# A change to a kernel

A Trainium2 kernel in Tile. Each change is traced through the code before it is run; then its result is given, and at the end why.

## The inputs

From the reference program:

~~~python
D_MODEL = 1024
BATCH = 1
SEQ = 512
DEPTH = 2
CHUNK = 64
N_A = max(1, DEPTH // 2)
N_B = DEPTH - N_A
GDN_HEADS = 8
GDN_HEAD_DIM = 128
GDN_WIDTH = GDN_HEADS * GDN_HEAD_DIM
CONV_WIDTH = 4
SB_HEADS = 16
SB_HEAD_DIM = 64
SB_WIDTH = SB_HEADS * SB_HEAD_DIM
Q_BLOCK = 128
EPS = 1e-6
DEPTH_2 = 1
ATT_HEADS = 16
ATT_KV_HEADS = 2
ATT_HEAD_DIM = 64
WINDOW = 128
ROPE_DIM = ATT_HEAD_DIM // 4
ROPE_THETA = 500000.0
ML_HEADS = 8
ML_QK_DIM = 64
ML_V_DIM = 128
ML_CHUNK = 64
GATE_CAP = 15.0
PEER_HEADS = 8
PEER_KEY_DIM = 128
N_KEYS = 128
N_EXPERTS = N_KEYS * N_KEYS
PEER_TOPK = 16
PEER_TOKEN_BLOCK = 128
ATT_Q_W = ATT_HEADS * ATT_HEAD_DIM
ATT_KV_W = ATT_KV_HEADS * ATT_HEAD_DIM
ML_QK_W = ML_HEADS * ML_QK_DIM
ML_V_W = ML_HEADS * ML_V_DIM
IN_SPLITS = (ATT_Q_W, ATT_KV_W, ATT_KV_W, ML_QK_W, ML_QK_W, ML_V_W, ML_HEADS, ML_HEADS, ML_V_W, D_MODEL, D_MODEL)
IN_WIDTH = ATT_Q_W + 2 * ATT_KV_W + 2 * ML_QK_W + 2 * ML_V_W + 2 * ML_HEADS + 2 * D_MODEL
def setup_inputs(seed=0):
    out = dict(first_inputs(seed))
    for name, value in second_inputs(seed + 1).items():
        if name != "x":
            out[name + "_2"] = value
    return out
def setup_inputs(seed=0):
    import zlib
    import numpy as np
    out = dict(_drawn_inputs(seed))
    spreads = {}
    factors = {'norm_g': 3.134,
     'o_gain_a': 4.105,
     'kv_norm_g': 5.047,
     'b_ada_kv': 3.674,
     'k_gain': 8.0,
     'q_gain_b': 8.0,
     'ml_i_bias_2': 64.0,
     'q_norm_gain_2': 37.782,
     'k_norm_gain_2': 33.661,
     'attn_sinks_2': 64.0,
     'ml_out_norm_gain_2': 30.4,
     'norm1_gain_2': 2.878,
     'norm2_gain_2': 8.0}
    for name, (base, spread) in spreads.items():
        noise = np.random.default_rng([zlib.crc32(name.encode()), seed]).standard_normal(out[name].shape)
        drawn = base * np.exp(spread * noise) if base else spread * noise
        out[name] = __import__('jax').numpy.asarray(drawn.astype(out[name].dtype))
    for name, factor in factors.items():
        out[name] = (out[name] * factor).astype(out[name].dtype)
    return out
~~~

## The kernel

This version passes the check below. Parts that the changes do not touch are left out, as marked.

~~~python
import math
from contextlib import ExitStack, contextmanager
import numpy as np
import concourse.bass as bass
import concourse.tile as tile
from concourse import mybir
from concourse._compat import with_exitstack
F32 = mybir.dt.float32
F32R = mybir.dt.float32r
I32 = mybir.dt.int32
U32 = mybir.dt.uint32
BF16 = mybir.dt.bfloat16
# ... lines 13 to 15 left out
P = 128
T = 512
D = 1024
KC = D // P
NT = T // P
EPS = 1e-6
NEG = -float(2.0 ** 100)
CONST = {n: i for i, n in enumerate((
    "id", "one", "bd", "nui", "sbm", "dcm", "str", "lv0", "lv1", "lv2", "lv3", "lv4", "lv5", "lv0t",
    "wp", "wc", "sel"))}
def run(steps, n=10 ** 6):
    for _ in range(n):
        if next(steps, run) is run:
            break
def weave(main, fill, n):
    owed = 0.0
    for _ in main:
# ... lines 33 to 35 left out
class Net:
    def __init__(self, ctx, tc, a, dump=None):
        self.ctx, self.tc, self.nc, self.a = ctx, tc, tc.nc, a
        self._dump = dump
        self.const = ctx.enter_context(tc.tile_pool(name="const", bufs=1))
        self.xp = ctx.enter_context(tc.tile_pool(name="xp", bufs=1))
# ... lines 42 to 48 stand in the diff
    def dump(self, name, ap):
        if self._dump and name in self._dump:
            self.nc.sync.dma_start(self._dump[name], ap)
    def ring(self, blocks, raw, split, part=KC):
        self.wstack.close()
        self.blocks, self.part = blocks, part
        self.uid += 1
        self.wr = self.wstack.enter_context(self.tc.tile_pool(name=f"wr{self.uid}", bufs=raw, side="right"))
        self.ws = self.wstack.enter_context(self.tc.tile_pool(name=f"ws{self.uid}", bufs=split, side="right"))
    def pj(self):
        if self.spare:
            tag = self.spare.pop(0)
            if tag != "pj":
                return self.pg(tag)
        self.uid += 1
        return self.ps.tile([P, 512], F32, tag="pj", name=f"pj{self.uid}")
    def psum(self, stack, **bufs):
        self.uid += 1
        self.pp = stack.enter_context(self.tc.tile_pool(name=f"pp{self.uid}", bufs=1, space=bass.MemoryType.PSUM))
        self.pbufs = bufs
        self.tag = next(iter(bufs))
    def pg(self, tag=None):
        self.uid += 1
        tag = tag or self.tag
        return self.pp.tile([P, 512], F32, tag=tag, name=f"{tag}{self.uid}", bufs=self.pbufs[tag])
    def load_const(self, pool, names, dtype=F32):
        nc = self.nc
        out = []
        for n in names:
            t = pool.tile([P, P], F32, name=f"c_{n}")
            nc.sync.dma_start(t, self.a["consts"][CONST[n]])
            if dtype is not F32:
                tr = pool.tile([P, P], dtype, name=f"cr_{n}")
                nc.vector.tensor_copy(tr, t)
                t = tr
            out.append(t)
        return out
    def split(self, h, l, src, ea=None, eb=None):
        nc = self.nc
        if ea is None:
            nc.scalar.activation(h, src, AF.Copy)
        else:
            ea.tensor_copy(h, src)
        return (eb or nc.vector).tensor_tensor(l, src, h.bitcast(F32), op=ALU.subtract)
    def mm3(self, out, lh, ll, rh, rl, start, stop):
        mm = self.nc.tensor.matmul
        mm(out, lh, rh, start=start, stop=False)
        mm(out, lh, rl, start=False, stop=False)
        mm(out, ll, rh, start=False, stop=stop)
    def colsum(self, out, sq, n, first=True, last=True):
        for i in range(NT):
            self.nc.tensor.matmul(out[:, i:i + 1], sq[:, i * P:(i + 1) * P], self.ones[:, :1], start=first and i == 0,
                                  stop=last, skip_group_check=True)
    def rsqrt(self, pool, src, shape, scale, name, bufs=None):
        nc = self.nc
# ... lines 104 to 110 stand in the diff
        for i in range(NT):
            self.nc.tensor.transpose(p[:, i * P:(i + 1) * P], cols[:, i:i + 1].to_broadcast([P, P]), self.ident)
        return p
    def setup(self):
        nc, a, const = self.nc, self.a, self.const
        self.cols = const.tile([P, a["cols"].shape[1]], F32, name="cols")
        nc.scalar.dma_start(self.cols, a["cols"])
        self.mhalf = const.tile([P, 32], F32, name="mhalf")
        nc.gpsimd.memset(self.mhalf, -0.5)
        self.ident, self.ones, sel = self.load_const(const, ("id", "one", "sel"))
        self.selr = const.tile([P, 16], F32R, name="selr")
        nc.vector.tensor_copy(self.selr, sel[:, :16])
    def col(self, name, i=0, n=None):
        o, w = COLS[name]
        if n is None:
            return self.cols[:, o:o + w]
        return self.cols[:, o + i:o + i + n]
    def xtile(self, name):
        return self.xp.tile([P, KC, T], F32, tag="x", name=name)
    def ada_setup(self, pool, tp):
        nc = self.nc
        c = pool.tile([P, D], F32, name="c_rep")
        nc.sync.dma_start(c, self.a["c"].to_broadcast([P, D]))
        t = tp.tile([P, D], F32, tag="ada", name="c_tanh")
        nc.scalar.activation(t, c, AF.Tanh, scale=0.5)
# ... lines 136 to 138 left out
    def ada(self, pool, w, j, bias, out, off=False):
        nc = self.nc
        self.uid += 1
        raw = pool.tile([P, D], F32, tag="ada", name=f"ada{self.uid}")
        nc.sync.dma_start(raw, w[j])
# ... lines 144 to 150 left out
    def rstd(self, pool, xT, name, psum=None):
        nc = self.nc
        v, self.rms = self.rms, None
        if v is None:
            sums = [None, None]
            for k in range(KC):
                sq = pool.tile([P, T], F32, tag="sq", name=f"sq_{name}{k}", bufs=KC if name == "l0" else 3)
                sums[k % 2] = self.square(xT[:, k], sq, sums[k % 2], nc.gpsimd if k % 2 else nc.vector)
            v = self.mean(sums, name)
        return self.rows_of(v, psum)
    def square(self, x, sq, before, eng):
        self.nc.scalar.activation(sq, x, AF.Square)
        if before is not None:
            eng.tensor_tensor(sq, sq, before, op=ALU.add)
        return sq
    def mean(self, sq, name):
        p = self.pj()
        for n, s in enumerate(sq):
            self.colsum(p, s, 1, n == 0, n == len(sq) - 1)
# ... lines 170 to 185 stand in the diff
        n = len(bb.instructions)
        yield
        last = None
        for i in list(bb.instructions)[n:]:
            if i.engine == mybir.EngineType.PE:
                if last is not None:
# ... lines 192 to 194 left out
    def wtile(self, w, j0, n=2, ks=slice(0, KC)):
        nc = self.nc
        self.uid += 1
        raws = []
        for j in range(n):
            raw = self.wr.tile([P, KC, P], F32, tag="raw", name=f"wr{self.uid}_{j}")
# ... lines 201 to 209 stand in the diff
                o = slice(fs.start - f * self.part, fs.stop - f * self.part)
                for j, raw in enumerate(raws):
                    self.split(wh[:, j, o], wl[:, j, o], raw[:, fs], eb=nc.gpsimd if self.uid % 9 else nc.vector)
                parts[f] = wh, wl
            wh, wl = parts[f]
            return wh[:, :n, k % self.part], wl[:, :n, k % self.part]
        return at
    def proj_T(self, w, j0, nblk, act, cb, ks=slice(0, KC)):
        run(self.proj_steps(w, j0, nblk, act, cb, ks))
    def proj_steps(self, w, j0, nblk, act, cb, ks=slice(0, KC)):
        H, L = act
        for g in range(0, nblk, self.blocks):
# ... lines 222 to 226 left out
            for j in range(n):
                p = self.pj()
                for k in range(ks.start, ks.stop):
                    wh, wl = at(k)
                    self.mm3(p, wh[:, j], wl[:, j], H[:, k], L[:, k], k == ks.start, k == ks.stop - 1)
# ... lines 232 to 238 left out
    def proj_tok_steps(self, w, j0, nblk, act, cb):
        H, L = act
        for g in range(0, nblk, 2):
            n = min(2, nblk - g)
            at = self.wtile(w, j0 + g, n)
            for i2 in range(0, NT, 2):
                p = self.pj()[:, :2 * n * P].rearrange("p (i c) -> p i c", i=2)
                for i in range(2):
                    tt = slice((i2 + i) * P, (i2 + i + 1) * P)
                    for k in range(KC):
                        self.mm3(p[:, i].rearrange("p (j c) -> p j c", j=n), H[:, k, tt], L[:, k, tt], *at(k), k == 0, k == KC - 1)
# ... lines 250 to 252 left out
    def proj_small(self, w16, act, cb):
        H, L = act
        p = self.pg()
        for i in range(NT):
            for k in range(KC):
# ... lines 258 to 264 stand in the diff
            src = x_in(j) if first else held.pop(j)
            out = x_out[:, j] if last else src
            if gate is None:
                nc.vector.tensor_tensor(out, src, p, op=ALU.add)
            else:
# ... lines 270 to 280 stand in the diff
    for name, w in widths:
        COLS[name] = (o, w)
        o += w
    return o
# ... lines 285 to 287 left out
              ("alog", 1), ("dtb", 1), ("mib", 1), ("mfb", 1), ("sink", 16), ("invf", 8)])
class Gdn(Net):
    SPARE_SB, SPARE_2, SPARE_P = "pj pj l l", "pj pj l l", "pj pj s m"
    RAW, SB_, PART = 3, 3, 2
# ... lines 292 to 298 stand in the diff
        nc, tc, a = self.nc, self.tc, self.a
        H_, DH = 8, 128
        self.mods = self.const.tile([P, 64], F32, name="mods")
        m = lambda o, n=8: self.mods[:, o:o + n]
        self.mod0, self.mod1, self.modk = m(0, 24), m(24, 24), m(48, 16)
        with ExitStack() as st:
            self.ring(1, self.RAW, self.SB_, self.PART)
            self.psum(st, n=2, v0=1, v1=1, s0=1, s1=1)
            hp = st.enter_context(tc.tile_pool(name="g_h", bufs=1))
            rw = st.enter_context(tc.tile_pool(name="g_rows", bufs=1))
            ap = st.enter_context(tc.tile_pool(name="g_ada", bufs=2))
            ac = st.enter_context(tc.tile_pool(name="g_adac", bufs=1))
# ... lines 311 to 314 left out
            rts = ExitStack()
            rt = rts.enter_context(tc.tile_pool(name="g_rt", bufs=1))
            with tc.tile_pool(name="g_t", bufs=2) as tmp, tc.tile_pool(name="g_ada0", bufs=self.A0) as ap0:
                xT = self.xtile("x0")
# ... lines 319 to 323 left out
                w16 = [tmp.tile([P, KC, 40], dt, name=f"w16{n}", bufs=1) for n, dt in (("", F32), ("h", F32R), ("l", F32R))]
# ... lines 325 to 327 left out
                parts = {}
                for k in range(KC):
                    if k % 2 == 0:
                        for cb, (p, raw) in first.items():
                            nc.sync.dma_start(raw[:, k:k + 2], w[cb][:, k:k + 2])
                        if k == 0:
                            nc.sync.dma_start(w16[0], a["w16_a"])
                            self.split(w16[1], w16[2], w16[0])
                    for j in (8 + k, k):
                        self.ada(ap0, a["w_ada"][0], j, self.col("b_ada", j, 1), self.mod0[:, j:j + 1], j in self.OFF)()
                    nc.vector.scalar_tensor_tensor(sc[:, k:k + 1], self.mod0[:, 8 + k:9 + k], 1.0, self.col("norm_g", k, 1),
                                                   op0=ALU.add, op1=ALU.mult)
                    self.modnorm_block(tmp, xT, r, sc, self.mod0[:, :8], hH, hL, "l0", k)
                    for cb, (p, raw) in first.items():
                        if k % 2 == 0:
                            parts[cb] = [tmp.tile([P, 2, P], F32R, tag=f"w0{s}", name=f"w0{s}{cb}_{k}", bufs=self.WB) for s in "hl"]
                            self.split(*parts[cb], raw[:, k:k + 2], eb=nc.gpsimd)
                        wh, wl = parts[cb]
                        self.mm3(p, wh[:, k % 2], wl[:, k % 2], hH[:, k], hL[:, k], k == 0, k == KC - 1)
                    self.mm3(pba[:40], w16[1][:, k], w16[2][:, k], hH[:, k], hL[:, k], k == 0, k == KC - 1)
                first = {cb: p for cb, (p, _) in first.items()}
# ... lines 349 to 354 stand in the diff
            dtb = self.col("dtb")[:8]
            nea = rw.tile([8, 1], F32, name="nea")
            nc.scalar.activation(nea, self.col("alog")[:8], AF.Exp)
            nc.scalar.activation(t1, pa, AF.Abs, bias=dtb)
            nc.scalar.activation(t1, t1, AF.Exp, scale=-1.0)
            nc.scalar.activation(t1, t1, AF.Ln, bias=1.0)
            nc.vector.tensor_scalar(t2, pa, dtb, 0.0, op0=ALU.add, op1=ALU.max)
            nc.vector.tensor_tensor(t1, t1, t2, op=ALU.add)
# ... lines 363 to 366 left out
            nc.scalar.activation(t2, G, AF.Exp)
            Gc = G.rearrange("p (n c) -> p n c", c=64)
            nc.vector.tensor_tensor(kd.rearrange("p (n c) -> p n c", c=64), Gc[:, :, 63:64].to_broadcast([8, 8, 64]), Gc,
                                    op=ALU.subtract)
            nc.scalar.activation(kd, kd, AF.Exp)
            nc.scalar.activation(beta, pb, AF.Tanh, scale=0.5)
# ... lines 373 to 385 left out
            self.hs = st.enter_context(tc.tile_pool(name="g_hs", bufs=1))
# ... lines 387 to 408 left out
            late = [(w_, j0 + j, bias[:, j:j + 1], o[:, j:j + 1]) for w_, j0, n, bias, o in (
# ... lines 410 to 438 left out
            while late or came:
                if came:
                    came.pop(0)()
                if late:
                    came.append(self.ada(ap, *late.pop(0), len(late) % self.LV != 0))
            oH = hp.tile([P, KC, T], F32R, tag="hH", name="oH")
            oL = hp.tile([P, KC, T], F32R, tag="hL", name="oL")
            for k in range(KC):
                self.split(oH[:, k], oL[:, k], oT[:, k])
            x1 = {}
            def x_in(j):
                t = hd.tile([P, T], F32, tag="y", name=f"xi{j}", bufs=self.YB) if j < self.YB else \
                    hd.tile([P, T], F32, tag="z", name=f"xi{j}", bufs=4)
                nc.scalar.dma_start(t, a["xT"][j * P:(j + 1) * P, :])
                return t
            class Out:
                def __getitem__(_, at):
# ... lines 456 to 462 stand in the diff
    def rep(self, j, rr):
        p = self.pg()
        self.nc.tensor.matmul(p, self.selr[:, j:j + 1].to_broadcast([P, P]), rr, start=True, stop=True)
        return p
    def gdn_head(self, hd, h, q, k, v, z, gcol, rows, oT):
        nc = self.nc
        dcm, strm, lvs, lv0t = self.masks
        mm = nc.tensor.matmul
        self.tag = "n"
        new = lambda tag, shape, bufs=1: hd.tile([P] + shape, F32, tag=tag, name=f"{tag}{h}", bufs=bufs)
        late = lambda tag, shape, bufs=1: self.hs.tile([P] + shape, F32, tag=tag, name=f"{tag}{h}", bufs=bufs)
        v4 = lambda t: t.rearrange("p (i c) -> p i c", i=NT)
        cols = late("cols", [4, NT], 4)
        rk, bk, kwc, rq = (cols[:, n] for n in range(4))
        ss = new("kss", [NT], 2)
        sq = new("sq", [T], 2)
        pk = self.pg()
        for i in range(NT):
            nc.tensor.transpose(pk[:, i * P:(i + 1) * P], k[:, i * P:(i + 1) * P], self.ident)
# ... lines 482 to 494 left out
        sq = new("sq", [T], 2)
# ... lines 496 to 503 left out
        A, B = late("A", [NT, P], 3), new("B", [NT, P], 2)
# ... lines 505 to 508 left out
        nc.gpsimd.tensor_tensor(B, A, strm.unsqueeze(1).to_broadcast([P, NT, P]), op=ALU.mult)
# ... lines 510 to 527 left out
        nc.vector.tensor_tensor(vb, v4(p), rk.unsqueeze(2).to_broadcast([P, NT, P]), op=ALU.mult)
# ... lines 529 to 538 left out
        nc.vector.tensor_tensor(X, bc(self.ident), X, op=ALU.subtract)
        nc.vector.tensor_tensor(XT, bc(self.ident), XT, op=ALU.subtract)
# ... lines 541 to 596 left out
        for _ in range(2):
# ... lines 598 to 600 left out
        nc.gpsimd.tensor_tensor(o, o, r.unsqueeze(2).to_broadcast([P, NT, P]), op=ALU.mult)
# ... lines 602 to 605 left out
class Sb(Gdn):
    def headnorm(self, pool, name, gain, out, after=None, swap=None):
# ... lines 608 to 624 left out
        def turn(g, n):
            for j in range(n):
                for which in (0, 1)[:1 if swap is None else 2]:
                    pT = self.pg(self.TT)
                    for t2 in range(0, NT, 2):
                        src = xs[t2][:, :, 2 * j:2 * j + 2]
                        if which:
                            sw = pool.tile([P, 2, 2, 64], F32, tag="nsw", name=f"nsw_{name}{g}_{t2}")
                            for e in range(2):
                                nc.gpsimd.tensor_copy(sw[:, :, e], src[:, :, 1 - e])
                            src = sw
                        for i in range(2):
                            t0 = (t2 + i) * P
                            nc.tensor.transpose(pT[:, t0:t0 + P], src[:, i].rearrange("p a b -> p (a b)"), self.ident)
                    nc.scalar.activation(swap if which else out(g + j), pT, AF.Copy, scale=gain)
        return cb
    def sb(self, x1):
        nc, tc, a = self.nc, self.tc, self.a
        with ExitStack() as st:
            self.ring(2, self.R1, *self.S1)
            self.psum(st, l=6)
            self.TT = "l"
            hp = st.enter_context(tc.tile_pool(name="s_h", bufs=1))
            kv = st.enter_context(tc.tile_pool(name="s_kv", bufs=1))
            wk = st.enter_context(tc.tile_pool(name="s_wk", bufs=2))
            big = lambda tag, name: hp.tile([P, KC, T], F32R, tag=tag, name=name)
            kH, kL, hH, hL = big("kH", "kH"), big("kL", "kL"), big("hH1", "hH1"), big("hL1", "hL1")
            idr, sbm, nui = self.load_const(kv, ("id", "sbm", "nui"), F32R)
            nones = kv.tile([P, P], F32R, name="nones")
            nc.vector.tensor_scalar(nones, self.ones, -1.0, None, op0=ALU.mult)
            r = self.rstd(wk, x1, "l1")
            tc.keep_in_program_order(nc.scalar.preload_act_table_set("natural_log_exp_and_others"))
            sk, sc = kv.tile([P, KC], F32, name="sck"), kv.tile([P, KC], F32, name="sc1")
            nc.vector.scalar_tensor_tensor(sk, self.modk[:, 8:16], 1.0, self.col("kv_norm_g"), op0=ALU.add, op1=ALU.mult)
            nc.vector.scalar_tensor_tensor(sc, self.mod1[:, 8:16], 1.0, self.col("norm_g", 8, 8), op0=ALU.add, op1=ALU.mult)
            qg = kv.tile([P, 1], F32, name="qg8")
            nc.vector.tensor_scalar(qg, self.col("q_gain"), 0.125, None, op0=ALU.mult)
            self.spare = self.SPARE_SB.split()
            self.modnorm(wk, x1, r, sk, self.modk[:, :8], kH, kL, "lk", "q1", 4)
            self.modnorm(wk, x1, r, sc, self.mod1[:, :8], hH, hL, "l1", "q1", 4)
            kT = kv.tile([P, KC, T], F32, name="kT")
            v = kv.tile([P, NT, D], F32, name="v")
# ... lines 667 to 669 left out
            oH, oL = big("kH", "oH1"), big("kL", "oL1")
            z = {}
            def silu_z(j, p):
                t = z[j] = wk.tile([P, T], F32, tag="z1", name=f"z1_{j}", bufs=3)
                nc.vector.tensor_scalar(t, p, -80.0, None, op0=ALU.max)
                nc.scalar.activation(t, t, AF.Exp, scale=-1.0)
                nc.scalar.activation(t, t, AF.Ln, bias=1.0)
                nc.scalar.activation(t, t, AF.Exp, scale=-1.0)
# ... lines 678 to 681 left out
                return q[j]
            for j2 in range(0, 8, 2):
                self.proj_tok(a["w_in_b"], j2, 2, (hH, hL), self.headnorm(wk, f"q{j2}", qg, lambda j: query(j2 + j)))
                self.proj_T(a["w_in_b"], 8 + j2, 2, (hH, hL), lambda j, p: silu_z(j2 + j, p))
                for j in (j2, j2 + 1):
# ... lines 687 to 693 stand in the diff
    def sb_pair(self, wk, j, kT, qT, v, idr, sbm, nui, nones):
        nc = self.nc
        mm = nc.tensor.matmul
        half = [slice(e * 64, e * 64 + 64) for e in range(2)]
        names = ("b0", "b1", "c0", "c1", "a0", "a1")
        bank = {n: self.pg()[:, :256 if n < "d" and n > "c" else T] for n in names}
# ... lines 700 to 703 left out
        with self.in_order():
            for e, b in order:
                mm(reg(bank, e, b), kT[half[e], b * P:(b + 1) * P], qT[half[e], b * P:],
                   start=b != 3, stop=False, skip_group_check=True)
        for e, b in order:
            mm(reg(bank, e, b)[:, :P], idr, sbm, start=False, stop=True, skip_group_check=True)
        sH, sL, wt = {}, {}, {}
        new = lambda tag, n, dt=F32, bufs=1: wk.tile([P, bank[n].shape[1]], dt, tag=tag, name=f"{tag}_{n}_{j}", bufs=bufs)
# ... lines 712 to 719 left out
        for n in names:
            e = int(n[1])
            for b in {"a": (0,), "b": (1, 3), "c": (2,)}[n[0]]:
                for b2 in range(b, NT):
                    m = nui if b2 == b else nones
                    R = reg(bank, e, b)[:, (b2 - b) * P:]
                    for s in (sH, sL):
                        mm(R, m, reg(s, e, b2), start=False, stop=True, skip_group_check=True)
            wt[n] = wk.tile([P, bank[n].shape[1]], F32, tag="spc" if n[0] == "c" else "sp", name=f"wt{n}_{j}",
                            bufs=2 if n[0] == "c" else self.SP)
            nc.scalar.activation(wt[n], bank[n], AF.Exp)
        po = self.pg()
        with self.in_order():
            for b in range(NT):
                for e in range(2):
                    h = 2 * j + e
                    mm(po[half[e], b * P:], v[:, b, h * 64:(h + 1) * 64], reg(wt, e, b), start=b == 0, stop=b == NT - 1)
        return po
TWO_PI_1, TWO_PI_2, TWO_PI_3 = 6.28125, 0.0019350051879882812, 3.019916050561733e-07
ROUND = 1.5 * 2.0 ** 23
# ... lines 740 to 746 stand in the diff
        nc.sync.dma_start(pi, self.a["pos"])
        pf = pool.tile([P, NT], F32, name="pos_f")
        nc.vector.tensor_copy(pf, pi)
        ang = pool.tile([P, NT, 8], F32, name="ang")
        nc.vector.tensor_tensor(ang, pf.unsqueeze(2).to_broadcast([P, NT, 8]),
                                self.col("invf").unsqueeze(1).to_broadcast([P, NT, 8]), op=ALU.mult)
# ... lines 753 to 759 stand in the diff
            if quarter:
                nc.vector.tensor_scalar(k, k, quarter, None, op0=ALU.subtract)
            src = ang
            for c in (TWO_PI_1, TWO_PI_2, TWO_PI_3):
                nc.vector.scalar_tensor_tensor(r, k, -c, src, op0=ALU.mult, op1=ALU.add)
                src = r
            nc.vector.tensor_scalar(r, r, 3.1415925, -3.1415925, op0=ALU.min, op1=ALU.max)
            nc.scalar.activation(r, r, AF.Sin)
            out.append(r)
        return out
    def rope(self, pool, cos, sin, gain, w):
        nc = self.nc
        def after(x, i2):
            g = gain.unsqueeze(1).unsqueeze(1).to_broadcast([P, 2, w, 64])
            nc.gpsimd.tensor_tensor(x, x, g, op=ALU.mult)
            c = cos[:, i2:i2 + 2].unsqueeze(2).to_broadcast([P, 2, w, 8])
            s = sin[:, i2:i2 + 2].unsqueeze(2).to_broadcast([P, 2, w, 8])
            t = pool.tile([P, 4, 2, w, 8], F32, tag=f"rope{w}", name="rope_t")
            x1, x2 = x[:, :, :, 0:8], x[:, :, :, 8:16]
            for k, (u, v) in enumerate(((x1, c), (x2, s), (x2, c), (x1, s))):
                nc.vector.tensor_tensor(t[:, k], u, v, op=ALU.mult)
            nc.vector.tensor_tensor(x1, t[:, 0], t[:, 1], op=ALU.subtract)
            nc.vector.tensor_tensor(x2, t[:, 2], t[:, 3], op=ALU.add)
        return after
    def window_logits(self, wk, j, t2, qT, kTx, wmask, idr):
        nc = self.nc
        mm = nc.tensor.matmul
        kv = j // 4
        sink = self.col("sink", 2 * j, 2).unsqueeze(1).to_broadcast([P, 2, 2])
        small = lambda n: wk.tile([P, 2, 2], F32, tag=n, name=f"{n}{j}_{t2}", bufs=3)
        mx, den, sm = small("mx"), small("den"), small("sm")
        lg = [self.pg("l").rearrange("p (i s) -> p i s", i=2) for e in range(2)]
        for e in range(2):
            for i in range(2):
                mm(lg[e][:, i], idr, wmask[t2 + i > 0], start=i == 0, stop=False, skip_group_check=True)
        for i in range(2):
            tb = t2 + i
            n = P if tb == 0 else 2 * P
            for e in range(2):
                pr = slice(e * 64, e * 64 + 64)
                mm(lg[e][:, i, 2 * P - n:], qT[pr, tb * P:(tb + 1) * P], kTx[e == kv][pr, (tb + 1) * P - n:(tb + 1) * P],
                   start=False, stop=i == 1, skip_group_check=True)
        for e in range(2):
            nc.vector.tensor_reduce(mx[:, :, e], lg[e], axis=AX.X, op=ALU.max)
        nc.vector.tensor_tensor(mx, mx, sink, op=ALU.max)
        nc.vector.tensor_tensor(den, sink, mx, op=ALU.subtract)
        nc.vector.tensor_scalar(mx, mx, -1.0, None, op0=ALU.mult)
        nc.scalar.activation(den, den, AF.Exp)
        Pm = [wk.tile([P, 2, 2 * P], F32, tag="Pm", name=f"Pm{j}_{t2}_{e}", bufs=4) for e in range(2)]
        for e in range(2):
            for i in range(2):
                nc.scalar.activation(Pm[e][:, i], lg[e][:, i], AF.Exp, bias=mx[:, i, e:e + 1], accum_out=sm[:, i, e:e + 1])
        nc.vector.tensor_tensor(den, den, sm, op=ALU.add)
        nc.vector.reciprocal(den, den)
        for e in range(2):
            for i in range(2):
                n = min(t2 + i + 1, 2)
# ... lines 817 to 830 left out
    def window_values(self, j, t2, po, PT, v):
        mm = self.nc.tensor.matmul
        kv = j // 4
# ... lines 834 to 841 left out
    def window_steps(self, wk, q, kTx, v, wmask, idr, aH, aL):
        units = [(j, t2) for j in range(8) for t2 in range(0, NT, 2)]
        Pm, po = {}, None
        for n in range(-1, len(units)):
            if n + 1 < len(units):
                j, t2 = units[n + 1]
                Pm[n + 1] = self.window_logits(wk, j, t2, q[j], kTx, wmask, idr)
# ... lines 849 to 851 left out
            j, t2 = units[n]
            PT = []
            for e in range(2):
                PT.append(self.window_turn(wk, j, t2, e, Pm[n]))
                yield
            if t2 == 0:
                po = self.pg("l")
            self.window_values(j, t2, po, PT, v)
            if t2:
                self.split(aH[:, j], aL[:, j], po)
            yield
    def gate_rows(self, rows, rw, tmp, act, out):
# ... lines 864 to 870 stand in the diff
        pi, pf = p[0:8], p[32:40]
        rt = rw
        rest = [rows[:8, k] for k in range(KC)]
        row = lambda n, w=T: rest.pop() if w == T else rt.tile([8, w], F32, name=f"m_{n}")
        bias = rt.tile([8, 2], F32, name="m_bias")
        nc.vector.tensor_scalar(bias[:, 0:1], self.col("mib")[:8], 1.0 / 15, None, op0=ALU.mult)
        nc.vector.tensor_scalar(bias[:, 1:2], self.col("mfb")[:8], 1.0 / 15, None, op0=ALU.mult)
        av, f, t, b, M = row("a"), row("f"), row("t"), row("b"), row("M")
        nc.scalar.activation(av, pi, AF.Tanh, bias=bias[:, 0:1], scale=1.0 / 15)
        nc.scalar.activation(f, pf, AF.Tanh, bias=bias[:, 1:2], scale=1.0 / 15)
        nc.vector.tensor_scalar(f, f, 15.0, None, op0=ALU.mult)
        nc.scalar.activation(t, f, AF.Abs)
        nc.scalar.activation(t, t, AF.Exp, scale=-1.0)
        nc.scalar.activation(t, t, AF.Ln, bias=1.0)
        nc.vector.scalar_tensor_tensor(f, f, 0.0, t, op0=ALU.min, op1=ALU.subtract)
# ... lines 886 to 910 left out
        nc.scalar.activation(b, b, AF.Exp, scale=-2.0)
# ... lines 912 to 928 left out
    def mlstm_pair(self, wk, j, qT, kT, mv, gcol, rr, selp, dcm, mo, hH, hL):
        nc = self.nc
        mm = nc.tensor.matmul
# ... lines 932 to 1012 left out
    def second(self, x):
        nc, tc, a = self.nc, self.tc, self.a
        w = a["w_in"]
        with ExitStack() as st:
            hp = st.enter_context(tc.tile_pool(name="c_h", bufs=1))
            ct = st.enter_context(tc.tile_pool(name="c_c", bufs=1))
# ... lines 1019 to 1021 left out
            mix = big("mix", "mix", F32)
            aH, aL = big("aH", "aH"), big("aL", "aL")
            dcm, = self.load_const(ct, ("dcm",))
            rw = st.enter_context(tc.tile_pool(name="m_rw", bufs=1))
            self.ring(2, 2, *self.S2)
            qk = st.enter_context(tc.tile_pool(name="m_qk", bufs=2))
            t = {}
            def mqk(j2):
                def keep(name, j, p, scale):
                    t[name, j] = qk.tile([P, T], F32, tag=name, name=f"{name}{j}")
                    nc.scalar.activation(t[name, j], p, AF.Copy, scale=scale)
                yield from self.proj_steps(w, 10 + j2, 2, act, lambda j, p: keep("mq", j2 + j, p, 1.0))
                yield from self.proj_steps(w, 14 + j2, 2, act, lambda j, p: keep("mk", j2 + j, p, 0.125))
            with ExitStack() as s1:
                self.TT = "l"
# ... lines 1037 to 1050 stand in the diff
                kT, kTs = c1.tile([P, T], F32, name="kT2"), c1.tile([P, T], F32, name="kTs2")
                v = c1.tile([P, NT, P], F32, name="v2")
                knorm = self.headnorm(wk, "ak", 1.0, lambda j: kT, self.rope(wk, cos, sin, self.col("kn"), 2), kTs)
                def kvcb(g, n, i2, p):
                    nc.vector.tensor_copy(v[:, i2:i2 + 2], p[:, :, P:])
# ... lines 1056 to 1061 left out
                def gates(c0, out, n0=0, n=KC):
                    def gate(j, p):
                        g = out(j)
                        nc.scalar.activation(g, p, AF.Tanh, scale=0.5)
                        nc.vector.tensor_scalar(g, g, 0.5, 0.5, op0=ALU.mult, op1=ALU.add)
                    return self.proj_steps(w, c0 + n0, n, act, lambda j, p: gate(n0 + j, p))
# ... lines 1068 to 1099 left out
            with ExitStack() as s2:
# ... lines 1101 to 1103 left out
                wk = s2.enter_context(tc.tile_pool(name="m_wk", bufs=2))
# ... lines 1105 to 1115 left out
                    g[j] = gp.tile([P, T], F32, tag="gate", name=f"gate{j}")
# ... lines 1117 to 1129 left out
                def branch(j, p):
                    nc.vector.tensor_tensor(g[j], g[j], p, op=ALU.mult)
                    nc.gpsimd.tensor_tensor(mix[:, j], mix[:, j], g[j], op=ALU.add)
                self.proj_T(a["w_branch_mlstm"], 0, 8, (mH, mL), branch)
            self.dump("mix", mix)
# ... lines 1135 to 1141 stand in the diff
    NH, K = 8, 16
    TG = 16
    JG = 8
    LAG = 4
    SPL = 0.25
    RATE_1 = 1.25
    PICK, BUILD = 0.125, 0.1667
    def peer(self, x, out, dense, sparse):
        nc, tc, a = self.nc, self.tc, self.a
        NH, K = self.NH, self.K
# ... lines 1152 to 1154 left out
        with ExitStack() as st:
            self.ring(2, 3, *self.S3)
            c = st.enter_context(tc.tile_pool(name="p_c", bufs=1))
            dram = st.enter_context(tc.tile_pool(name="p_dram", bufs=1, space=bass.MemoryType.DRAM))
            sx = ExitStack()
# ... lines 1160 to 1172 left out
            qT = s1.enter_context(tc.tile_pool(name="p_q", bufs=1)).tile([P, NH, T], F32, name="pqT")
            with tc.tile_pool(name="p_t", bufs=2) as tmp:
# ... lines 1175 to 1183 left out
            self.raw = st.enter_context(tc.tile_pool(name="p_raw", bufs=3, side="right"))
# ... lines 1185 to 1187 left out
            wk = s1.enter_context(tc.tile_pool(name="p_wk", bufs=1))
# ... lines 1189 to 1206 left out
            gate, d1, d2 = self.peer_pick(wk, i0, qT, keys, small)
# ... lines 1208 to 1216 left out
            for i in dense:
                gate, d1, d2 = self.peer_pick(wk, i, qT, keys, small)
# ... lines 1219 to 1226 left out
            self.combine(st, x, dense, i0, G, out, wait)
# ... lines 1228 to 1235 left out
    def peer_pick(self, wk, i, qT, keys, small):
        nc = self.nc
        NH, K = self.NH, self.K
# ... lines 1239 to 1261 left out
        gate = new("gate", [NH, K], bufs=2)
# ... lines 1263 to 1265 left out
        nc.vector.tensor_reduce(sm, gate, axis=AX.X, op=ALU.add)
        nc.vector.reciprocal(sm, sm)
        nc.vector.tensor_tensor(gate, gate, sm.unsqueeze(2).to_broadcast([P, NH, K]), op=ALU.mult)
# ... lines 1269 to 1298 left out
    def gate_matrix(self, wk, dram, i, gate, d1, d2, count):
# ... lines 1300 to 1307 left out
        for tg in range(P // TG):
            stage = wk.tile([P, P, TG], F32, tag="stage", name=f"stage{i}_{tg}", bufs=2)
            for t8 in range(0, TG, 8):
                self.fill(self.BUILD / 16)
                tt = slice(tg * TG + t8, tg * TG + t8 + 8)
                one = wk.tile([P, 8, P], F32, tag="one", name=f"one{i}_{tg}_{t8}", bufs=2)
# ... lines 1314 to 1331 left out
        for _ in range(n):
# ... lines 1333 to 1348 left out
    def table(self, name, j, eb, raw=None):
        h = self.tab.tile([P, KC * P], F32R, tag="th", name=f"{name}h{j}")
        l = self.tab.tile([P, KC * P], F32R, tag="tl", name=f"{name}l{j}")
        raw = (self.raw if raw is None else raw).tile([P, KC * P], F32, tag="raw", name=f"{name}r{j}")
        self.nc.sync.dma_start(raw, self.a[f"peer_{name}_j"][j])
        return h, l, self.split(h, l, raw, eb=eb)
    def activations(self, j, N, eb):
        wh, wl, ins = self.table("down", j, eb)
# ... lines 1357 to 1363 left out
    def combine(self, st, x, dense, i0, G, out, wait):
        nc, tc = self.nc, self.tc
        mm = nc.tensor.matmul
        JG, TG, ND = self.JG, self.TG, len(dense)
        N = ND * P
        wk = st.enter_context(tc.tile_pool(name="p_k", bufs=2))
        more = st.enter_context(tc.tile_pool(name="p_raw2", bufs=3, reuse_waits="tile"))
        banks = lambda name, bufs: st.enter_context(
            tc.tile_pool(name=name, bufs=bufs, space=bass.MemoryType.PSUM, reuse_waits="tile"))
# ... lines 1373 to 1410 left out
            o = self.raw.tile([P, D], F32, tag="raw", name=f"o{i}")
# ... lines 1412 to 1422 left out
def consts():
# ... lines 1424 to 1426 left out
    NEG = -float(2.0 ** 100)
# ... lines 1428 to 1441 left out
    sel = np.zeros((128, 128))
    for j in range(8):
        sel[j, j] = sel[32 + j, j] = sel[64 + j, 8 + j] = sel[96 + j, 8 + j] = 1.0
# ... lines 1445 to 1449 left out
def columns(i):
# ... lines 1451 to 1460 left out
    parts = [col(i["norm_g"]), col(i["b_ada"]), col(i["kv_norm_g"]), col(i["b_ada_kv"]),
# ... lines 1462 to 1466 left out
    return np.ascontiguousarray(np.concatenate(parts, axis=1))
# ... lines 1468 to 1480 left out
    A = {"consts": consts(), "cols": columns(i), "xT": np.ascontiguousarray(i["x"][0].T), "c": i["c"]}
# ... lines 1482 to 1485 left out
        A[n] = blocks(i[n][0])
# ... lines 1487 to 1490 left out
        A[n] = blocks(i[n + "_2"][0])
# ... lines 1492 to 1511 left out
~~~

## The check

Each version is built for the chip and then run in the instruction-level simulator with its race detector on. The run must end, and the outputs must be finite and agree with the reference within bounds. A version can fail by a data race, a semaphore race, a deadlock, NaN or inf, wrong values, a read of memory that it has not written, or a refusal by the build. The simulator fills memory that was never written with NaN and refuses most reads of bytes that still belong to an earlier tile. Tile gives a tile its slot at its first write; tiles of one tag take their slots in the order in which the code first writes them, while other ready work may be reordered; a deadlock over slots is found when the kernel is built. The race detector takes semaphore waits and drains, with what follows from them, as order. Queue order serves between TensorE's matmuls and transposes, except in the row-tile case below; on another engine it does not order a compute instruction's write after an earlier compute instruction's read, whatever the distance. It also counts as data races, when nothing orders them, two engines on one PSUM bank and 32-partition quadrant, reads included; two matmuls from different row tiles of one tiling mode into one bank and quadrant; and two Pool instructions in which different Q7 cores both read or both write the same 16 partitions, the cores being counted from each operand's start partition. A wait on an engine's compute instruction covers its earlier compute instructions. Most reads of SBUF or PSUM bytes last written under another tensor's name are refused, padding included.

## Change 1, to the kernel above

~~~diff
--- before.py
+++ after.py
@@ -42,7 +42,7 @@
         self.psst = ExitStack()
         self.ps = self.psst.enter_context(tc.tile_pool(name="ps", bufs=2, space=bass.MemoryType.PSUM))
         self.uid = 0
-        self.rms, self.spare = None, []
+        self.rms, self.spare, self.ahead = None, [], []
         self.wstack = ExitStack()
         ctx.callback(self.wstack.close)
         self.ring(2, 3, 2)
@@ -104,7 +104,7 @@
         n = math.prod(shape)
         v = pool.tile([P, n], F32, tag=f"rv{n}", name=f"rv_{name}", **({} if bufs is None else {"bufs": bufs}))
         nc.vector.tensor_scalar(v, src, scale, EPS, op0=ALU.mult, op1=ALU.add)
-        nc.gpsimd.tensor_tensor(v, v, self.mhalf[:, :n], op=ALU.pow)
+        self.power = nc.gpsimd.tensor_tensor(v, v, self.mhalf[:, :n], op=ALU.pow)
         return v
     def rows_of(self, cols, psum=None):
         p = self.pg(psum)
@@ -170,16 +170,23 @@
         return self.rsqrt(self.const, p[:, :NT], [NT], 1.0 / D, name)
     def modnorm(self, pool, xT, r, scale, shift, H, L, name, tag="n", bufs=None):
         for k in range(KC):
-            self.modnorm_block(pool, xT, r, scale, shift, H, L, name, k, tag, bufs)
-    def modnorm_block(self, pool, xT, r, scale, shift, H, L, name, k, tag="n", bufs=None):
+            self.modnorm_block(pool, xT, r, scale, shift, H, L, name, k, tag, bufs, shift is not None)
+    def modnorm_block(self, pool, xT, r, scale, shift, H, L, name, k, tag="n", bufs=None, late=False):
         nc = self.nc
         n = pool.tile([P, T], F32, tag=tag, name=f"n_{name}{k}", **({} if bufs is None else {"bufs": bufs}))
-        if shift is None:
+        eb = nc.gpsimd if k % 2 else nc.vector
+        if shift is None or late:
             nc.vector.scalar_tensor_tensor(n, xT[:, k], scale[:, k:k + 1], r, op0=ALU.mult, op1=ALU.mult)
         else:
             nc.vector.tensor_tensor(n, xT[:, k], r, op=ALU.mult)
             nc.scalar.activation(n, n, AF.Identity, scale=scale[:, k:k + 1], bias=shift[:, k:k + 1])
-        self.split(H[:, k], L[:, k], n, eb=nc.gpsimd if k % 2 else nc.vector)
+        if late:
+            nc.scalar.activation(H[:, k], n, AF.Identity, bias=shift[:, k:k + 1])
+            ins = eb.scalar_tensor_tensor(L[:, k], n, shift[:, k:k + 1], H[:, k].bitcast(F32), op0=ALU.add, op1=ALU.subtract)
+        else:
+            ins = self.split(H[:, k], L[:, k], n, eb=eb)
+        if eb is nc.vector:
+            self.normed = ins
     @contextmanager
     def in_order(self):
         tc, bb = self.tc, self.nc.cur_bb.bb
@@ -201,9 +208,13 @@
             nc.sync.dma_start(raw[:, ks], w[j0 + j][:, ks])
             raws.append(raw)
         parts = {}
+        ahead = [self.ahead.pop(0) for _ in range(2)] if self.ahead else []
         def at(k):
             f = k // self.part
             if f not in parts:
+              with ExitStack() as st:
+                for ins in ahead:
+                    st.enter_context(self.tc.issue_after(ins))
                 fs = slice(max(f * self.part, ks.start), min((f + 1) * self.part, ks.stop))
                 wh = self.ws.tile([P, self.blocks, self.part, P], F32R, tag="wh", name=f"wh{self.uid}")
                 wl = self.ws.tile([P, self.blocks, self.part, P], F32R, tag="wl", name=f"wl{self.uid}")
@@ -258,7 +269,7 @@
                 self.mm3(p[:, i * 16:(i + 1) * 16], H[:, k, i * P:(i + 1) * P], L[:, k, i * P:(i + 1) * P],
                          w16[0][:, k], w16[1][:, k], k == 0, k == KC - 1)
         cb(p[:, :NT * 16].rearrange("p (i c) -> p i c", i=NT))
-    def residual(self, w, act, gate, x_in, x_out, scratch=None, parts=(slice(0, KC),)):
+    def residual(self, w, act, gate, x_in, x_out, bank, scratch=None, parts=(slice(0, KC),)):
         nc = self.nc
         held = {}
         def cb(j, p, first, last):
@@ -270,11 +281,16 @@
                 nc.vector.scalar_tensor_tensor(out, p, gate[:, j:j + 1], src, op0=ALU.mult, op1=ALU.add)
             held[j] = out
             if last:
-                held["sq"] = self.square(out, src if scratch is None else scratch(j), held.get("sq"), nc.vector)
+                if j == 0:
+                    held["sums"] = self.pg(bank)
+                sq = src if scratch is None else scratch(j)
+                held["sq"] = nc.scalar.activation(sq, out, AF.Square)
+                self.colsum(held["sums"], sq, 1, j == 0, j == KC - 1)
         for ks in parts:
             self.proj_T(w, 0, KC, act, lambda j, p: cb(j, p, ks is parts[0], ks is parts[-1]), ks=ks)
         self.uid += 1
-        self.rms = self.mean([held["sq"]], f"x{self.uid}")
+        self.rms = self.rsqrt(self.const, held["sums"][:, :NT], [NT], 1.0 / D, f"x{self.uid}")
+        self.ahead = [held["sq"].ins, self.power.ins] * 6
 COLS = {}
 def _layout_cols(widths):
     o = 0
@@ -292,7 +308,7 @@
     FIRST, OFF, A0, WB, SPARE_0, SQ = (0, 8, 16), (), 12, 6, "v0", 8
     SP = 5
     YB = 8
-    EARLY_A, EARLY_OUT = (slice(0, 7), slice(7, 8)), (slice(0, 6), slice(6, 8))
+    EARLY_A, EARLY_OUT = (slice(0, 7), slice(7, 8)), (slice(0, 7), slice(7, 8))
     RATE, LV = 1.0, 100
     S1, S2, S3, R1 = (3, 4), (6, 2), (3, 4), 3
     def gdn(self):
@@ -349,6 +365,7 @@
             self.spare = self.SPARE_0.split()
             dcm, strm, *lvs, lv0t = self.load_const(rw, ("dcm", "str", "lv0", "lv1", "lv2", "lv3", "lv4", "lv5", "lv0t"))
             self.masks = dcm, strm, lvs, lv0t
+            self.window_masks()
             oT = self.xtile("oT")
             pb, pa = pba[0:8], pba[32:40]
             G, beta, beg, kd, t1, t2, rm = (rt.tile([8, T], F32, name=f"r_{n}") for n in ("G", "beta", "beg", "kd", "t1", "t2", "rm"))
@@ -456,7 +473,7 @@
                     if not x1:
                         x1[0] = self.xtile("x1")
                     return x1[0][at]
-            self.residual(a["w_out_a"], (oH, oL), self.mod0[:, 16:24], x_in, Out(), parts=self.EARLY_A)
+            self.residual(a["w_out_a"], (oH, oL), self.mod0[:, 16:24], x_in, Out(), "n", parts=self.EARLY_A)
             x1 = x1[0]
             self.dump("x1", x1)
         return x1
@@ -687,7 +704,7 @@
                     po = self.sb_pair(wk, j, kT[:, j], q[j], v, idr, sbm, nui, nones)
                     nc.vector.tensor_tensor(z[j], po, z[j], op=ALU.mult)
                     self.split(oH[:, j], oL[:, j], z[j])
-            self.residual(a["w_out_b"], (oH, oL), self.mod1[:, 16:24], lambda j: x1[:, j], x1,
+            self.residual(a["w_out_b"], (oH, oL), self.mod1[:, 16:24], lambda j: x1[:, j], x1, "l",
                           lambda j: wk.tile([P, T], F32, tag="nsq", name=f"sqx2_{j}", bufs=3), self.EARLY_OUT)
             self.dump("x2", x1)
         return x1
@@ -740,7 +757,20 @@
 class Second(Sb):
     TURN, GA, AHEAD, BESIDE = 14, 2, 24, 1.9
     GM = 0, 0, 0, 8
-    def rope_tables(self, pool):
+    def setup(self):
+        super().setup()
+        with self.tc.tile_pool(name="rope_t", bufs=1) as tmp:
+            self.early = [self.rope_tables(self.const, tmp)]
+    def window_masks(self):
+        nc = self.nc
+        idr, wp, wc = self.load_const(self.const, ("id", "wp", "wc"), F32R)
+        wmask = self.const.tile([P, 2, 2 * P], F32R, name="wmask")
+        nc.vector.memset(wmask[:, 0, :P].bitcast(F32), NEG)
+        nc.vector.tensor_copy(wmask[:, 1, :P], wp.bitcast(F32))
+        for i in range(2):
+            nc.vector.tensor_copy(wmask[:, i, P:], wc.bitcast(F32))
+        self.early[:0] = idr, [wmask[:, i] for i in range(2)]
+    def rope_tables(self, keep, pool):
         nc = self.nc
         n = NT * 8
         pi = pool.tile([P, NT], I32, name="pos_i")
@@ -753,7 +783,7 @@
         out = []
         for quarter in (0.25, 0.0):
             k = pool.tile([P, NT, 8], F32, name=f"turns{int(quarter * 4)}")
-            r = pool.tile([P, NT, 8], F32, name=f"rope{int(quarter * 4)}")
+            r = keep.tile([P, NT, 8], F32, name=f"rope{int(quarter * 4)}")
             nc.vector.tensor_scalar(k, ang, 1.0 / (2 * math.pi), quarter, op0=ALU.mult, op1=ALU.add)
             nc.vector.tensor_scalar(k, k, ROUND, None, op0=ALU.add)
             nc.vector.tensor_scalar(k, k, ROUND, None, op0=ALU.subtract)
@@ -864,7 +894,8 @@
         nc, a = self.nc, self.a
         w16 = [tmp.tile([P, KC, 40], dt, tag=f"w16{n}", name=f"w16b{n}", bufs=1) for n, dt in (("", F32), ("h", F32R), ("l", F32R))]
         nc.sync.dma_start(w16[0], a["w16_in"])
-        self.split(w16[1], w16[2], w16[0])
+        with self.tc.issue_after(self.normed.ins):
+            self.split(w16[1], w16[2], w16[0])
         p = self.pg()
         for k in range(KC):
             self.mm3(p[:40], w16[1][:, k], w16[2][:, k], act[0][:, k], act[1][:, k], k == 0, k == KC - 1)
@@ -1037,14 +1068,7 @@
                 self.psum(s1, l=6)
                 wk = s1.enter_context(tc.tile_pool(name="c_wk", bufs=2))
                 c1 = s1.enter_context(tc.tile_pool(name="c_c1", bufs=1))
-                idr, wp, wc = self.load_const(c1, ("id", "wp", "wc"), F32R)
-                wmask = c1.tile([P, 2, 2 * P], F32R, name="wmask")
-                nc.vector.memset(wmask[:, 0, :P].bitcast(F32), NEG)
-                nc.vector.tensor_copy(wmask[:, 1, :P], wp.bitcast(F32))
-                for i in range(2):
-                    nc.vector.tensor_copy(wmask[:, i, P:], wc.bitcast(F32))
-                wmask = [wmask[:, i] for i in range(2)]
-                cos, sin = self.rope_tables(c1)
+                idr, wmask, (cos, sin) = self.early
                 r = self.rstd(wk, x, "l2")
                 self.spare = self.SPARE_2.split()
                 self.modnorm(wk, x, r, self.col("norm1"), None, hH, hL, "l2", "qT", 4)
@@ -1135,7 +1159,8 @@
             xH, xL = big("hH2", "xH"), big("hL2", "xL")
             for k in range(KC):
                 self.split(xH[:, k], xL[:, k], mix[:, k])
-            self.residual(a["w_out"], (xH, xL), None, lambda j: x[:, j], x, lambda j: mix[:, j])
+            self.psum(st, q=1)
+            self.residual(a["w_out"], (xH, xL), None, lambda j: x[:, j], x, "q", lambda j: mix[:, j])
             self.dump("x3", x)
         return x
 class Peer(Second):
~~~

### Trace

1. The diff, in order.
 - `__init__`: new list `self.ahead`.
 - `rsqrt`: keeps the Pool instruction as `self.power`.
 - `modnorm` / `modnorm_block`: a `late` path. H is ACT Identity with bias `shift`; L is `scalar_tensor_tensor` on Vector or Pool. `self.normed` is kept.
 - `wtile`: pops two entries of `ahead` and traces its splits under `issue_after`.
 - `residual`: new `bank`; eight `colsum` calls accumulate into one PSUM tile, and `rsqrt` reads it; `ahead` gets 12 entries.
 - `EARLY_OUT` becomes 7+1 blocks.
 - `gdn`: calls `window_masks()` and passes bank "n". `sb` passes "l".
 - `Second.setup`: builds the rope tables early. `window_masks` loads "id", "wp", "wc" into `self.const`.
 - `rope_tables(keep, pool)`: the results go into `keep`.
 - `gate_rows`: the split goes behind `normed`.
 - `second`: the loads are replaced by `self.early`; `psum(st, q=1)` precedes the residual.

2. `late` path: is the value kept? Before, n = x·r, then n·scale + shift. Now n = (x·scale)·r, H = round(n + shift), L = (n + shift) − H. H + L is again n + shift up to fp32 rounding. For k=0, Vector writes n, ACT writes H, Vector writes L; for k=1, Pool writes L; k=7 is Pool as well. Vector has one PSUM tensor input, `r`, as in the `shift is None` path. Pool's L reads n, `shift` and H, all in SBUF. Whether Pool takes this three-operand form the Trainium skill does not say, so this stays a small unknown. `gdn` calls `modnorm_block` without `late`, so its path is unchanged.

3. `residual` sums. In `cb`, `last` is true only in the final part. At j=0, `held["sums"] = self.pg(bank)`. `colsum(..., j == 0, j == KC - 1)` starts at i=0 only: that matmul clears the bank's bits, columns 1 to 3 find clear bits and overwrite, and j=1..7 add. The Trainium skill's PSUM page states this rule of first_mm clearing a whole bank per quadrant. Could another group's start fall in that bank? The projections use `pj`, another tile, and two live tiles never share a bank. Vector reads columns 0..3 only after the j=7 matmuls, by the tile dependency. All four columns are written.

4. Are the scratch tiles safe? In `gdn`, sq is `src`, a "y" tile with YB = 8 slots for eight blocks. In `sb`, "nsq" has 3 slots, each freed after its four matmuls. In `second`, sq is `mix[:, j]`, overwritten after the xH/xL splits read it; Tile tracks that write after read. The key `held.pop(j)` is an integer and does not meet "sums" or "sq".

5. Banks. "n" exists in `psum(st, n=2, ...)` and "l" in `psum(st, l=6)`. In `second`, s1 and s2 are closed before `psum(st, q=1)`, so `ps` (2 banks) plus q (1) is 3 of 8. The leftover `spare` list holds four entries, which the many projections consume.

6. `issue_after` edges. `ahead` points at an ACT square and a Pool power, both traced before any `wtile` that pops them; six pairs serve six weight tiles. Every edge runs from a later instruction to an earlier one, so trace order satisfies them. `self.normed` is a Vector instruction of an earlier `modnorm`, set at k=0,2,4,6. No cycle arises from these edges alone.

7. Rope tables. `pos_i`, `ang` and the turns live in "rope_t", closed after use; `r` lives in `const` under "rope1" and "rope0", two distinct names. `self.col("invf")` reads `cols`, which `super().setup()` loads first. `self.early` is then `[[cos, sin]]`, and `early[:0] =` puts idr and the mask list in front, giving the three items that `idr, wmask, (cos, sin)` unpacks. The mask parts [0,:P], [1,:P] and both P: halves are all written.

8. The loads in `window_masks`. `self.load_const(self.const, ("id", "wp", "wc"), F32R)` runs `pool.tile([P, P], F32, name=f"c_{n}")` with no tag. The setup already ran `self.load_const(const, ("id", "one", "sel"))` in the same pool, `tile_pool(name="const", bufs=1)`. Both calls ask for "c_id". Is the slot shared? An untagged tile takes its name as tag: in `load_const` one Python variable `t` serves every constant, and in `gdn` seven live `r_{n}` rows come from one generator in a bufs=1 pool, so distinct names must mean distinct slots, and equal names one slot.

9. Who holds that slot? The first c_id is `self.ident`, kept for the whole kernel. It is released only after all its accessors, among them `nc.tensor.transpose(pk..., self.ident)` in every head, `headnorm`'s `turn`, and `rows_of`. The second c_id gets its slot at its first write, the sync DMA in `load_const`, so that DMA waits for the last reader of `self.ident`. Formerly the "id" load of the window went into `c1`, and `sb`'s goes into `kv`; neither met the setup's tile.

10. Does the last reader depend on the new tile? The new c_id is copied to `cr_id`, which is `idr`; `window_logits` starts each bank with `mm(lg[e][:, i], idr, ...)`. Those logits feed aH, mix, x, and the residual's `self.rms`. The norm that consumes it is `rstd`, which ends in `rows_of`, transposing with `self.ident`. Peer's call and `window_turn`'s body are left out, but `rms` is only consumed through `rstd`. So the release waits for a transpose that needs the logits, which need idr, which needs the DMA, which needs the release: a cycle whatever the schedule. `wp` and `wc` have fresh names and raise nothing.

11. Remaining: `EARLY_OUT` 7+1 changes only which k blocks go first; part = 4 or 2 splits are cut by `max`/`min` in `fs`. Nothing arises there.

12. Weighing: the arithmetic and banks close. The repeated "c_id" in a one-slot pool is certain on every schedule if name serves as tag, and would be found at build time as a slot deadlock. The lesser doubt is Pool's operand form. The forecast is a deadlock.

Verdict before the run: it deadlocks (chance of passing: 14 in 100).

### Result

The version was refused by the build.

~~~text
ValueError: I-5106: Engine Pool is invalid for TensorScalarPtr instruction. Must be DVE. A scalar_tensor_tensor runs only on the Vector engine (DVE), and the compiler refuses the program. Use nc.vector.scalar_tensor_tensor
  line 1445, in network: x = net.sb(x)
  line 680, in sb: self.modnorm(wk, x1, r, sk, self.modk[:, :8], kH, kL, "lk", "q1", 4)
  line 173, in modnorm: self.modnorm_block(pool, xT, r, scale, shift, H, L, name, k, tag, bufs, shift is not None)
  line 185, in modnorm_block: ins = eb.scalar_tensor_tensor(L[:, k], n, shift[:, k:k + 1], H[:, k].bitcast(F32), op0=ALU.add, op1=ALU.subtract)
~~~

## Trying a fix

I-5106 refuses `scalar_tensor_tensor` on Pool. Line 680, in `sb`, calls `modnorm` with `self.modk[:, :8]` as shift, so line 173 passes `late` true. With `eb = nc.gpsimd if k % 2 else nc.vector`, k=0 builds and k=1 sends line 185's `eb.scalar_tensor_tensor` to Pool. The new `late` branch set this off; the old split used a two-tensor subtraction. A repair can issue that form from Vector for every k, which keeps the late shift.

The error stopped the trace before slots were assigned, so the cycle of steps 8 to 10 remains: `window_masks` requests `c_id` again in the one-slot `const` pool, where `self.ident` still holds it. Copying `idr` from `self.ident` removes that second load and keeps the early masks.

~~~diff
--- before.py
+++ after.py
@@ -183,5 +183,5 @@
         if late:
             nc.scalar.activation(H[:, k], n, AF.Identity, bias=shift[:, k:k + 1])
-            ins = eb.scalar_tensor_tensor(L[:, k], n, shift[:, k:k + 1], H[:, k].bitcast(F32), op0=ALU.add, op1=ALU.subtract)
+            ins = nc.vector.scalar_tensor_tensor(L[:, k], n, shift[:, k:k + 1], H[:, k].bitcast(F32), op0=ALU.add, op1=ALU.subtract)
         else:
             ins = self.split(H[:, k], L[:, k], n, eb=eb)
@@ -764,5 +764,7 @@
     def window_masks(self):
         nc = self.nc
-        idr, wp, wc = self.load_const(self.const, ("id", "wp", "wc"), F32R)
+        idr = self.const.tile([P, P], F32R, name="cr_id")
+        nc.vector.tensor_copy(idr, self.ident)
+        wp, wc = self.load_const(self.const, ("wp", "wc"), F32R)
         wmask = self.const.tile([P, 2, 2 * P], F32R, name="wmask")
         nc.vector.memset(wmask[:, 0, :P].bitcast(F32), NEG)
~~~

Every printed `scalar_tensor_tensor` now runs on Vector, whose late inputs all lie in SBUF from partition 0, so the refusal is gone. `idr` has its own tile and only reads `self.ident`, which closes the slot cycle without adding bytes. The remaining risks are hidden by the early stop: the space of the longer-lived masks in `const`, and ordering cycles from the `issue_after` edges together with weight slots and left-out code. A pass is more likely than not. Chance of passing: 73 in 100.

The patched version was refused by the build.

~~~text
ValueError: Not enough space for pool "s_wk" with 52.125 kb per partition, max_allocated=0 in MemoryType.SB. There was 48.09375 kb per partition left
  Pool allocated at kernel.py:666
  line 1536, in kernel: network(tc, args, out)
~~~

### A second try, on top of the first

The first fault is gone: no Pool form is refused, and the patch now stops at another fault that it hid. "s_wk" needs 52.125 kb and 48.09375 are left, 4.03125 too few.

`window_masks` and `Second.setup` put into the kernel-long `const` pool what used to live in `c1`. Per partition `cr_id`, `c_wp`, `cr_wp`, `c_wc` and `cr_wc` take 0.5 kb each, `wmask` 2 kb and the two rope tables 0.25, together 4.75. Without them 52.84375 kb would be left, a slack of 0.71875. The tables fit in it; the masks' 4.5 kb, or `wmask` alone, do not.

The fault is the masks' lifetime. Building them in `c1`, just before their use, keeps the rope tables early and spares `sb` and the peer stage.

~~~diff
--- before.py
+++ after.py
@@ -366,5 +366,4 @@
             dcm, strm, *lvs, lv0t = self.load_const(rw, ("dcm", "str", "lv0", "lv1", "lv2", "lv3", "lv4", "lv5", "lv0t"))
             self.masks = dcm, strm, lvs, lv0t
-            self.window_masks()
             oT = self.xtile("oT")
             pb, pa = pba[0:8], pba[32:40]
@@ -761,16 +760,16 @@
         super().setup()
         with self.tc.tile_pool(name="rope_t", bufs=1) as tmp:
-            self.early = [self.rope_tables(self.const, tmp)]
-    def window_masks(self):
-        nc = self.nc
-        idr = self.const.tile([P, P], F32R, name="cr_id")
+            self.early = self.rope_tables(self.const, tmp)
+    def window_masks(self, pool):
+        nc = self.nc
+        idr = pool.tile([P, P], F32R, name="cr_id")
         nc.vector.tensor_copy(idr, self.ident)
-        wp, wc = self.load_const(self.const, ("wp", "wc"), F32R)
-        wmask = self.const.tile([P, 2, 2 * P], F32R, name="wmask")
+        wp, wc = self.load_const(pool, ("wp", "wc"), F32R)
+        wmask = pool.tile([P, 2, 2 * P], F32R, name="wmask")
         nc.vector.memset(wmask[:, 0, :P].bitcast(F32), NEG)
         nc.vector.tensor_copy(wmask[:, 1, :P], wp.bitcast(F32))
         for i in range(2):
             nc.vector.tensor_copy(wmask[:, i, P:], wc.bitcast(F32))
-        self.early[:0] = idr, [wmask[:, i] for i in range(2)]
+        return idr, [wmask[:, i] for i in range(2)]
     def rope_tables(self, keep, pool):
         nc = self.nc
@@ -1071,5 +1070,6 @@
                 wk = s1.enter_context(tc.tile_pool(name="c_wk", bufs=2))
                 c1 = s1.enter_context(tc.tile_pool(name="c_c1", bufs=1))
-                idr, wmask, (cos, sin) = self.early
+                idr, wmask = self.window_masks(c1)
+                cos, sin = self.early
                 r = self.rstd(wk, x, "l2")
                 self.spare = self.SPARE_2.split()
~~~

In `sb` only the 0.25 kb of rope tables remains of the addition, inside the 0.71875 of slack, so "s_wk" fits. `c1` holds less than in the passing kernel, since the float `c_id` and the tables' scratch are absent. The peer stage carries 0.25 kb more, and its slack is unseen. Ordering cycles from the `issue_after` edges and left-out lines also remain untested, because both builds stopped earlier. A pass is still likelier than not. Chance of passing: 72 in 100.

The patched version passed the check.

The pass confirms the Vector form and that the build now finds the space for `s_wk`. The patched version was not run on a chip. It cures both refusals shown. It gives up the early window masks, now built in `c1`, and Pool's share of the late subtraction. The rope tables, sums and `issue_after` edges stay. No run tested the `self.ident` copy alone, so the `c_id` slot cycle, which the first try states as fact, is unproven.

## Why change 1 failed

The first refusal states the rule: `scalar_tensor_tensor` runs only on the Vector engine. Before the change, odd blocks sent Pool only `split`'s `tensor_tensor` subtraction, a different instruction, and `gdn` still takes that path because it leaves `late` false.

The second refusal gives another rule: a tile with a slot of its own in the kernel-long `const` pool takes its bytes from every SBUF pool that is open later, whatever stage reads it. While the masks lived in `c1`, `sb` did not pay for them.

On a chip. The build refuses this version, so no program exists and nothing reaches a chip.

The trace in hindsight. Step 2 reached the exact line and left Pool's three-operand form as "a small unknown". Operand memory was checked, legality on the engine was not. The printed code gave a sign, not a proof: every other `scalar_tensor_tensor` printed is on `nc.vector`. An unproved pair of engine and instruction, met on every build, deserved more weight than step 12's "lesser doubt".

Step 7 moved the rope tables and step 8 the masks into `const`, but no step added up their bytes. The trace printed no free space for `sb`, so the refusal could not be computed, yet a longer lifetime in a full kernel should have been listed as a risk.

Steps 8 to 10 rested the forecast on two "c_id" tiles sharing one slot. That distinct names have distinct slots does not prove that a repeated name shares one. The first build stopped before a slot deadlock could be reported, and both tries had removed the repeat, so the deadlock was never tested.

To carry over. When a change issues a different instruction through a variable engine such as `eb`, check that each engine it can hold accepts that instruction; `scalar_tensor_tensor` is refused on Pool although `tensor_tensor` is accepted there. When it moves tiles to a longer-lived pool, add their bytes to every stage that the pool now spans.
